# A change to a kernel

A Trainium2 kernel in raw Bass for eight cores. Each change is traced through the code before it is run; then its result is given, and at the end why.

## The inputs

From the reference program:

~~~python
D_MODEL = 1024
BATCH = 8
SEQ = 2048
DEPTH = 4
DEC_BATCH = 32
DEC_SEQ = 64
PAST_LEN = 1024
CHUNK = 64
HEAD_DIM = 64
N_HEADS = 8
KV_HEADS = 2
GROUP = N_HEADS // KV_HEADS
WINDOW = 128
WIN_CHUNKS = WINDOW // CHUNK
ATTN_WIDTH = N_HEADS * HEAD_DIM
KV_WIDTH = KV_HEADS * HEAD_DIM
CONV_DIM = 256
CONV_W = 3
MEM_HEADS = 4
MEM_WIDTH = MEM_HEADS * HEAD_DIM
N_MEM = 256
MIX_WIDTH = ATTN_WIDTH + CONV_DIM + MEM_WIDTH
SPLIT_IDX = [ATTN_WIDTH, ATTN_WIDTH + KV_WIDTH, ATTN_WIDTH + 2 * KV_WIDTH,
             ATTN_WIDTH + 2 * KV_WIDTH + CONV_DIM, ATTN_WIDTH + 2 * KV_WIDTH + 2 * CONV_DIM,
             ATTN_WIDTH + 2 * KV_WIDTH + 3 * CONV_DIM]
IN_WIDTH = ATTN_WIDTH + 2 * KV_WIDTH + 3 * CONV_DIM + MEM_WIDTH
D_FF = ((8 * D_MODEL // 3 + 255) // 256) * 256
EPS = 1e-6
ATTN_SCALE = HEAD_DIM ** -0.5
NEG = -1e30
kernel_name = "hymba_swa_sink_shortconv_memxattn_stream"
def setup_inputs(seed: int = 0) -> dict:
    key = jax.random.key(seed)
    ks = jax.random.split(key, 24)
    f32 = jnp.float32
    nrm = lambda k, shape, scale: jax.random.normal(k, shape, f32) * scale
    gain = lambda k, shape: 1.0 + 0.05 * jax.random.normal(k, shape, f32)
    win_rows = min(WINDOW, PAST_LEN)
    return {
        "x_prompt": nrm(ks[0], (BATCH, SEQ, D_MODEL), 1.0),
        "x_sample": nrm(ks[1], (DEC_BATCH, DEC_SEQ, D_MODEL), 1.0),
        "mem_prompt": nrm(ks[2], (BATCH, N_MEM, D_MODEL), 1.0),
        "cache_win_k": nrm(ks[3], (DEPTH, DEC_BATCH, win_rows, KV_HEADS, HEAD_DIM), 1.0),
        "cache_win_v": nrm(ks[4], (DEPTH, DEC_BATCH, win_rows, KV_HEADS, HEAD_DIM), 1.0),
        "cache_conv": nrm(ks[5], (DEPTH, DEC_BATCH, CONV_W - 1, CONV_DIM), 1.0),
        "cache_mem_k": nrm(ks[6], (DEPTH, DEC_BATCH, N_MEM, MEM_HEADS, HEAD_DIM), 1.0),
        "cache_mem_v": nrm(ks[7], (DEPTH, DEC_BATCH, N_MEM, MEM_HEADS, HEAD_DIM), 1.0),
        "attn_norm_g": gain(ks[8], (DEPTH, D_MODEL)),
        "w_in": nrm(ks[9], (DEPTH, D_MODEL, IN_WIDTH), D_MODEL ** -0.5),
        "q_norm_g": gain(ks[10], (DEPTH, HEAD_DIM)),
        "k_norm_g": gain(ks[11], (DEPTH, HEAD_DIM)),
        "sinks": nrm(ks[12], (DEPTH, N_HEADS), 0.5),
        "conv_w": nrm(ks[13], (DEPTH, CONV_W, CONV_DIM), CONV_W ** -0.5),
        "mem_norm_g": gain(ks[14], (DEPTH, D_MODEL)),
        "w_mem_kv": nrm(ks[15], (DEPTH, D_MODEL, 2 * MEM_WIDTH), D_MODEL ** -0.5),
        "mq_norm_g": gain(ks[16], (DEPTH, HEAD_DIM)),
        "mk_norm_g": gain(ks[17], (DEPTH, HEAD_DIM)),
        "out_norm_g": gain(ks[18], (DEPTH, MIX_WIDTH)),
        "w_out": nrm(ks[19], (DEPTH, MIX_WIDTH, D_MODEL), MIX_WIDTH ** -0.5),
        "ffn_norm_g": gain(ks[20], (DEPTH, D_MODEL)),
        "w_gate_up": nrm(ks[21], (DEPTH, D_MODEL, 2 * D_FF), D_MODEL ** -0.5),
        "w_down": nrm(ks[22], (DEPTH, D_FF, D_MODEL), D_FF ** -0.5),
    }
~~~

## The kernel

This version passes the check below. Parts that the changes do not touch are left out, as marked.

~~~python
import numpy as np
from contextlib import ExitStack
import concourse.bass as bass
import concourse.mybir as mybir
from concourse.bass_utils import run_bass_kernel_spmd
F32 = mybir.dt.float32
BF16 = mybir.dt.bfloat16
AF = mybir.ActivationFunctionType
ALU = mybir.AluOpType
DEPTH = 4
D = 1024
NCORES = 8
NG = 4
T = 576
TP = 512
H = 288
EPS = 1e-6
# ... lines 18 to 24 left out
XBUF = [[0, 1, 2, 3], [4, 5, 6, 7], [8, 9, 0, 1], [2, 3, 4, 5]]
ITEMS = ["w0", "m0", "w1", "w2", "w3", "ws", "m1", "ms"]
NI = len(ITEMS)
BEFORE = [next((t for t in range(s) if ORDER[t] == (ORDER[s][0] - 1, ORDER[s][1])), -1) for s in range(NS)]
MEMSTEP = {1: 1, 3: 2, 5: 3}
INPUTS = ["q0", "cc0", ".q0", "q1", "cx0", ".q1", "q2", "cc1", ".q2", "q3", "cx1", ".q3", "h", "k", "v", ".k", "m0", "cb0", ".m0", "m1", "cb1",
          ".m1"]
FILL = [28, 0, 28, 28, 28, 28, 28, 28, 48, 56]
XSQUARE = (3, 5)
# ... lines 34 to 39 stand in the diff
UPS = ((0, 1), (2, 3))
class Signal:
    def __init__(self, sem, by=1):
        self.sem, self.by, self.n, self.value = sem, by, 0, {}
    def mark(self, *key):
        self.n += self.by
        self.value[key] = self.n
        return self.sem, self.by
    def at(self, *key):
        return self.sem, self.value.get(key, 0)
class Waits:
    def __init__(self, e):
        self.e, self.seen = e, {}
    def wait_ge(self, sem, value):
        if self.e is not None and self.seen.get(sem.name, 0) < value:
            self.seen[sem.name] = value
            self.e.wait_ge(sem, value)
class Nothing:
    def then_inc(self, sem, by):
        return self
    def wait_ge(self, sem, value):
        return self
    def matmul(self, *a, **k):
        return self
    def activation(self, **k):
        return self
    def tensor_tensor(self, **k):
        return self
# ... lines 68 to 75 left out
    def dma_start(self, **k):
        return self
def halves(ap, n=H):
    return ap.rearrange("p (b n) -> p b n", b=2)[:, :, 0:n]
def build_program():
# ... lines 81 to 86 left out
    xT_in = din("xT", [NG, 4, 128, 2 * T])
# ... lines 88 to 118 left out
    with ExitStack() as es:
        def sb(name, shape, dt):
            return es.enter_context(nc.sbuf_tensor(name, shape, dt))
        def signal(name, by=1):
            return Signal(es.enter_context(nc.semaphore(name)), by)
        xp = [sb("x%d" % i, [128, 2, T], F32) for i in range(10)]
        xa = sb("xa", [128, 8, T], BF16)
# ... lines 126 to 128 left out
        kh = sb("kh", [128, T], BF16)
# ... lines 130 to 133 left out
        a_f = sb("a_f", [128, 4, T], F32)
# ... lines 135 to 137 left out
        sq = [sb("sq%d" % i, [128, 2, T], F32) for i in range(2)]
        sqs = [sb("sqs%d" % i, [128, T], BF16) for i in range(2)]
        sqh = sb("sqh0", [128, T], BF16)
        rs = [sb("rs%d" % i, [128, T], F32) for i in range(4)]
# ... lines 142 to 154 left out
        ones1024 = sb("ones1024", [128, 128], BF16)
# ... lines 156 to 159 left out
        mrstd = sb("mrstd", [128, 256], F32)
        act = sb("act", [128, NJ, T], BF16)
        xs = [xa[:].rearrange("p a t -> p (a t)").bitcast(F32)[:, 2 * T * i:2 * T * i + 2 * T].rearrange("p (a t) -> p a t", a=2)
              for i in range(2)]
        ps = [es.enter_context(nc.psum_tensor("ps%d" % i, [128, 1024], F32)) for i in range(4)]
        mm_in, mm_hn, mm_sc, mm_pv = signal("mm_in"), signal("mm_hn"), signal("mm_sc"), signal("mm_pv")
        mm_ns, mm_out, mm_up, mm_dn, mm_mem = signal("mm_ns"), signal("mm_out"), signal("mm_up"), signal("mm_dn"), signal("mm_mem")
        a_uq, a_sqh, a_ln, a_rs, a_v = signal("a_uq"), signal("a_sqh"), signal("a_ln"), signal("a_rs"), signal("a_v")
        a_sq, a_exp, a_dln, a_den, a_silu = signal("a_sq"), signal("a_exp"), signal("a_dln"), signal("a_den"), signal("a_silu")
        a_mem, a_sink, a_cb, a_lift = signal("a_mem"), signal("a_sink"), signal("a_cb"), signal("a_lift")
        v_set, v_uq, v_kf, v_kh, v_stg = signal("v_set"), signal("v_uq"), signal("v_kf"), signal("v_kh"), signal("v_stg")
        v_add, v_sqs, v_xa, v_mx, v_x = signal("v_add"), signal("v_sqs"), signal("v_xa"), signal("v_mx"), signal("v_x")
        v_act, v_pb, v_cb, v_den, v_at = signal("v_act"), signal("v_pb"), signal("v_cb"), signal("v_den"), signal("v_at")
# ... lines 173 to 178 stand in the diff
        st_g, st_p = [signal("st_g%d" % i, 16) for i in range(4)], [signal("st_p%d" % i, 16) for i in range(2)]
        st_y, st_m, st_d = [signal("st_y%d" % i, 16) for i in range(4)], [signal("st_m%d" % i, 16) for i in range(4)], signal("st_d", 16)
# ... lines 181 to 188 stand in the diff
            return gtab[:, l * GL + j: l * GL + j + n]
        def xc(g, c):
            return xp[XBUF[g][c // 2]][:, c % 2, :]
        def xpair(g, i):
            return xp[XBUF[g][i]]
        def mc(c):
            return xp[8 + c // 4][:, c // 2 % 2, 256 * (c % 2):256 * (c % 2) + 256]
        def mpair(i):
            return xp[8 + i // 2][:, i % 2, 0:512]
        def u2(u, n=H):
            return halves(ps[u][:], n)
# ... lines 200 to 238 left out
        def tensor_program(e):
            w = Waits(e)
            free = {}
            def tile(*key, k=8):
                n = place[key]
                width = WD.shape[-1] if key[0] == "dn" else 2048
                w.wait_ge(*ld_w[n % NW].at(n))
                return wb[n % NW][:, 0:width].rearrange("p (k n) -> p k n", k=k)
            def bank(u):
                for b in (u, (u, 0), (u, 1)):
                    if b in free:
                        for sem, value in free[b] if isinstance(free[b], list) else [free[b]]:
                            w.wait_ge(sem, value)
            def half_product(u, b, wv, co, src, si, chunk=None):
                for kc in range(8):
                    if chunk is not None:
                        w.wait_ge(*chunk(kc))
                    m = e.matmul(ps[u][:, 512 * b:512 * b + H], wv[:, kc, co:co + 128], src[:, kc, H * si:H * si + H], start=kc == 0,
                                 stop=kc == 7)
                return m
            def product(u, wv, co, src, sem, by, chunk=None):
                half_product(u, 0, wv, co, src, 0, chunk)
                half_product(u, 1, wv, co, src, 1).then_inc(sem, by)
            def sums(u, ones, src, sem, by, first=True, last=True):
                for si in range(2):
                    m = e.matmul(ps[u][:, 512 * si:512 * si + H], ones[:], src[:, H * si:H * si + H], start=first, stop=last)
                m.then_inc(sem, by)
            def inputs(s):
# ... lines 267 to 272 stand in the diff
                        if s:
                            w.wait_ge(*v_sqs.at(s - 1, "h"))
                            bank(u)
                            sums(u, ones1024, sqs[0], *mm_ns.mark(s - 1, "h"))
                            free[u] = a_ln.at(s - 1, "h")
                        continue
                    if name[0] == ".":
                        w.wait_ge(*a_sqh.at(s, name[1:]))
                        bank(u)
                        sums(u, bd64, sqh, *mm_hn.mark(s, name[1:]))
                        free[u] = a_ln.at(s, name[1:])
                        continue
# ... lines 285 to 290 stand in the diff
                            o = ps[u][:, 128 * tt:128 * tt + 128]
                            for kc in range(8):
                                m = e.matmul(o, xa[:, kc, t0:t0 + 128], wv[:, kc, 128:256], start=kc == 0, stop=kc == 7)
                        m.then_inc(*mm_in.mark(s, name))
                        free[u] = v_stg.at(s, "v")
                    else:
                        product(u, wv, co, xa, *mm_in.mark(s, name), chunk=(lambda kc: v_xa.at(s, kc)) if name == "q0" else None)
                        free[u] = {"q": a_uq, "m": a_uq, "k": v_kf, "cc": a_uq, "cx": v_pb, "cb": a_cb}[name.rstrip("0123")].at(s, name)
                    if s == 0 and name == "cx1":
                        memory(0, 1, 2)
            def memory(l, ua, ub):
                mn = memn(l)
                wv = tile("mem", l, 7)
                bank(ua)
                for c in range(2):
                    for kc in range(8):
                        w.wait_ge(*v_mem.at(l, "n", kc))
                        m = e.matmul(ps[ua][:, 512 * c:512 * c + 256], wv[:, kc, 128 * c:128 * c + 128], mn[kc], start=kc == 0, stop=kc == 7)
                    m.then_inc(*mm_mem.mark(l, "k%d" % c))
                free[ua] = a_mem.at(l, "k1")
                wv = tile("mem", l, 8)
                bank(ub)
                for kt in range(2):
# ... lines 314 to 316 left out
                    m.then_inc(*mm_mem.mark(l, "v%d" % kt))
                free[ub] = a_mem.at(l, "v1")
                bank(ua)
                for c in range(2):
                    w.wait_ge(*a_mem.at(l, "q%d" % c))
                    e.matmul(ps[ua][:, 512 * c:512 * c + 256], bd64[:], sqs[c][:, 0:256], start=True, stop=True).then_inc(
                        *mm_mem.mark(l, "s%d" % c))
                free[ua] = a_mem.at(l, "l1")
            def scores(s, k):
# ... lines 326 to 333 left out
                w.wait_ge(*v_car.at(BEFORE[s]))
# ... lines 335 to 377 left out
            def values(s, k):
                g, l = ORDER[s]
                item = ITEMS[k]
                u = value_bank(s, k)
                bank(u)
                pp = pT[2 * (k % 2):2 * (k % 2) + 2]
                for h in range(2):
                    w.wait_ge(*(v_msk.at(s, k, h) if item in ("w0", "w1", "w2", "w3") else a_exp.at(s, k, h)))
                if item == "ws":
                    w.wait_ge(*ld_c["vc"].at(s))
                    for h in range(2):
                        for kd in range(2):
                            m = e.matmul(ps[u][:, 512 * h:512 * h + 256], vones(4 if kd else 9, h), pTs[h][:, 256 * kd:256 * kd + 256],
                                         start=kd == 0, stop=kd == 1)
                        m.then_inc(*mm_pv.mark(s, k, h))
                elif item == "ms":
                    for i in range(4):
                        w.wait_ge(*ld_mvc[i].at(s))
                    for h in range(2):
                        for c in range(2):
                            for kt in range(2):
                                m = e.matmul(ps[u][:, 512 * h + 64 * c:512 * h + 64 * c + 64], vones(26 + 2 * kt + c, h),
                                             pp[h][:, 0, 128 * c + 64 * kt:128 * c + 64 * kt + 64], start=kt == 0, stop=kt == 1)
                        m.then_inc(*mm_pv.mark(s, k, h))
                elif item[0] == "m":
                    c = int(item[1])
                    w.wait_ge(*v_mem.at(l, "v1"))
                    for h in range(2):
                        for kt in range(2):
                            m = e.matmul(ps[u][:, 512 * h:512 * h + 512], vones(10 + 4 * l + 2 * kt + c, h), pp[h][:, kt, :], start=kt == 0,
                                         stop=kt == 1)
                        m.then_inc(*mm_pv.mark(s, k, h))
                else:
                    p = int(item[1])
                    w.wait_ge(*a_v.at(s))
                    k0 = 0 if 4 * g + p > 0 else 1
                    for h in range(2):
                        for kd in range(k0, 2):
                            vi = p if kd else p - 1 if p else 5 + l
                            m = e.matmul(ps[u][:, 512 * h:512 * h + 512], vones(vi, h), pp[h][:, kd, :], start=kd == k0, stop=kd == 1)
                        m.then_inc(*mm_pv.mark(s, k, h))
                free[u] = [a_dln.at(s, k), v_lift.at(s, k)] if item[0] == "m" else [v_den.at(s, k), a_lift.at(s, k)]
            def down(s):
                free[0, 0] = free[0, 1] = free[0]
                for c in range(8):
                    for si in range(2):
                        for k in range(NJ):
                            if k % 11 == 0:
                                wv = tile("dn", s, c, k // 11, k=11)
# ... lines 427 to 437 left out
            def attention(s):
# ... lines 439 to 452 left out
                for k in range(NI):
# ... lines 454 to 459 left out
                    if k == NI - 2:
                        bank(1)
                        w.wait_ge(*v_sqs.at(s, "a0"))
                        sums(1, ones512, sqs[1], *mm_ns.mark(s, "a0"), last=False)
                        w.wait_ge(*v_sqs.at(s, "a1"))
                        sums(1, ones512, sqs[0], *mm_ns.mark(s, "a1"), first=False)
                        free[1] = a_ln.at(s, "a")
                w.wait_ge(*v_sqs.at(s, "mem"))
# ... lines 468 to 471 left out
            def outputs(s):
                for c in range(8):
                    u = TURN[c % 4]
                    wv = tile("out", s, c // 2)
# ... lines 476 to 483 left out
            def last_outputs():
                s = LAST
                for si in range(2):
                    for c in range(8):
                        b = (8 * si + c) % 7
                        wv = tile("out", s, c // 2)
                        bank((b // 2, b % 2))
                        half_product(b // 2, b % 2, wv, 128 * (c % 2), mx, si, (lambda kc: v_mx.at(s, *(("a", kc) if kc < 4 else (
                            "conv", 1) if kc < 6 else ("mem", kc - 6)))) if c + si == 0 else None).then_inc(*mm_out.mark(s, c, si))
# ... lines 493 to 495 left out
            def last_sums(si):
                w.wait_ge(*v_sqs.at(LAST, "h", si))
                bank((3, 1))
                e.matmul(ps[3][:, 512:512 + H], ones1024[:], sqs[0][:, H * si:H * si + H], start=True, stop=True).then_inc(
                    *mm_ns.mark(LAST, "h", si))
                free[3, 1] = a_ln.at(LAST, "h", si)
            def last_up():
                s = LAST
                for si in range(2):
                    if si:
                        last_sums(1)
                    for j in range(2):
                        wv = tile("up", s, j)
                        for half in range(2):
                            u = UPS[j][half]
                            bank((u, si))
                            m = half_product(u, si, wv, 128 * half, mx, si, (lambda kc: v_mx.at(s, "h", kc, si)) if j + half == 0 else None)
                            if si:
                                m.then_inc(*mm_up.mark(s, j, half))
# ... lines 515 to 526 stand in the diff
                    for half in range(2):
                        u = UPS[j % 2][half]
                        bank(u)
# ... lines 530 to 544 stand in the diff
                if s < LAST:
                    outputs(s)
                    inputs(s + 1)
                else:
                    last_outputs()
                    last_up()
                up(s)
            for _ in down(LAST):
                pass
        def scalar_program(e):
# ... lines 555 to 557 left out
            def ring(key, reader):
                i = turn[0] % 4
                turn[0] += 1
                rs_slot[key] = i
                if i in taken:
                    w.wait_ge(*taken[i])
                taken[i] = reader
                return rs[i]
            def rsqrt(u, key, reader):
                r = ring(key, reader)
                e.activation(out=halves(r[:]), in_=u2(u), func=AF.Ln, bias=EPS).then_inc(*a_ln.mark(*key))
                w.wait_ge(*a_ln.at(*key))
                e.activation(out=r[:], in_=r[:], func=AF.Exp, scale=-0.5).then_inc(*a_rs.mark(*key))
            def square(out, src, *key):
                e.activation(out=out, in_=src, func=AF.Square).then_inc(*a_sq.mark(*key))
            def head(s, name, before=None):
                c = {"q": 0, "m": 4, "c": 6}[name[0]] + int(name[-1])
                w.wait_ge(*mm_in.at(s, name))
                e.activation(out=halves(uq[:, c, :]), in_=u2(bank_of[name]), func=AF.Copy).then_inc(*a_uq.mark(s, name))
                if name[0] != "c":
                    if before is not None:
                        w.wait_ge(*mm_hn.at(s, before))
                    w.wait_ge(*a_uq.at(s, name))
                    e.activation(out=sqh[:], in_=uq[:, c, :], func=AF.Square).then_inc(*a_sqh.mark(s, name))
            def head_norm(s, name):
                w.wait_ge(*mm_hn.at(s, name))
                rsqrt(bank_of["." + name], (s, name), v_stg.at(s, "k") if name == "k" else v_uq.at(s, name))
            def inputs(s):
                sums = [name[1:] for name in INPUTS if name[0] == "."]
                for n, name in enumerate(INPUTS):
                    if name == "h":
                        if s:
                            w.wait_ge(*mm_ns.at(s - 1, "h"))
                            rsqrt(bank_of["h"], (s - 1, "h"), v_mx.at(s - 1, "h", 7))
                    elif name[0] == ".":
                        head_norm(s, name[1:])
                    elif name == "k":
                        w.wait_ge(*v_kf.at(s, "k"))
                        w.wait_ge(*mm_hn.at(s, sums[sums.index("k") - 1]))
                        e.activation(out=sqh[:], in_=kf[:], func=AF.Square).then_inc(*a_sqh.mark(s, "k"))
                    elif name == "v":
                        u = bank_of["v"]
                        w.wait_ge(*mm_in.at(s, "v"))
                        if s:
                            w.wait_ge(*v_car.at(s - 1))
                        e.activation(out=vtok[:, 0:4], in_=ps[u][:, 0:512].rearrange("p (t h n) -> p t h n", t=4, h=2), func=AF.Copy)
                        e.activation(out=vtok[64:128, 4], in_=ps[u][64:128, 512:640].rearrange("p (t n) -> p t n", t=2),
                                     func=AF.Copy).then_inc(*a_v.mark(s))
                    elif name in ("cb0", "cb1"):
                        w.wait_ge(*mm_in.at(s, name))
                        e.activation(out=halves(a_f[:, int(name[2]), :]), in_=u2(bank_of[name]), func=AF.Copy).then_inc(*a_cb.mark(s, name))
                    elif name not in ("cx0", "cx1"):
                        head(s, name, None if name in ("q0", "cc0", "cc1") else sums[sums.index(name) - 1])
                    if n == 0 and s:
                        hsquare(s - 1, 2)
                    if n == H3 and s:
                        w.wait_ge(*v_add.at(s - 1, "h2"))
                        square(sq[0][:], xpair(ORDER[s - 1][0], 3)[:], s - 1, "h3")
                    if name == "cx1" and s == 0:
                        memory(0, 1, 2)
            def memory(l, ua, ub):
                for c in range(2):
                    w.wait_ge(*mm_mem.at(l, "k%d" % c))
                    if l:
                        w.wait_ge(*v_at.at(2 * l - 1, NI - 1))
                    e.activation(out=mst[c], in_=ps[ua][:, 512 * c:512 * c + 256], func=AF.Copy).then_inc(*a_mem.mark(l, "k%d" % c))
                for c in range(2):
                    w.wait_ge(*a_mem.at(l, "k%d" % c))
                    w.wait_ge(*mm_ns.at(2 * l if l else 0, "x1"))
                    e.activation(out=sqs[c][:, 0:256], in_=mst[c], func=AF.Square).then_inc(*a_mem.mark(l, "q%d" % c))
                for kt in range(2):
                    w.wait_ge(*mm_mem.at(l, "v%d" % kt))
                    e.activation(out=mst[2 + kt], in_=ps[ub][:, 512 * kt:512 * kt + 256], func=AF.Copy).then_inc(*a_mem.mark(l, "v%d" % kt))
                for c in range(2):
                    w.wait_ge(*mm_mem.at(l, "s%d" % c))
                    e.activation(out=mrs[c], in_=ps[ua][:, 512 * c:512 * c + 256], func=AF.Ln, bias=EPS).then_inc(*a_mem.mark(l, "l%d" % c))
                for c in range(2):
                    w.wait_ge(*a_mem.at(l, "l%d" % c))
                    e.activation(out=mrs[c], in_=mrs[c], func=AF.Exp, scale=-0.5).then_inc(*a_mem.mark(l, "r%d" % c))
# ... lines 637 to 654 left out
            def weigh(s, k):
# ... lines 656 to 658 left out
                if item[0] == "m":
                    if k > 1:
                        w.wait_ge(*v_at.at(s, k - 2))
# ... lines 662 to 665 left out
                else:
# ... lines 667 to 670 left out
                    w.wait_ge(*v_den.at(s, k))
# ... lines 672 to 675 left out
            def xsquare(s, i):
                w.wait_ge(*x_ready(s, i))
                w.wait_ge(*mm_in.at(s - 1, "cb1"))
                if i > 1:
                    w.wait_ge(*v_add.at(s, "x%d" % (i - 1)))
                square(xs[1 if i == 0 else 0], xpair(ORDER[s][0], i)[:], s, "x%d" % i)
# ... lines 682 to 695 left out
            def attention(s):
# ... lines 697 to 706 left out
                for k in range(NI):
                    if k + 1 < NI:
                        exps(s, k + 1)
                    if s == 0 and k == 0:
                        w.wait_ge(*mm_ns.at(s, "conv"))
                        rsqrt(0, (s, "conv"), v_mx.at(s, "conv", 1))
                    if k == NI - 1:
                        w.wait_ge(*mm_ns.at(s, "a1"))
# ... lines 715 to 717 left out
                    if k == NI - 2:
                        w.wait_ge(*v_at.at(s, ITEMS.index("ws")))
                        w.wait_ge(*v_sqs.at(s, "conv"))
                        square(sq[1][:], a_f[:, 0:2, :], s, "a0")
                        w.wait_ge(*v_add.at(s - 1, "h3"))
# ... lines 723 to 727 left out
                w.wait_ge(*v_at.at(s, NI - 1))
                w.wait_ge(*v_sqs.at(s, "a0"))
# ... lines 730 to 732 left out
                w.wait_ge(*mm_ns.at(s, "mem"))
                rsqrt(2, (s, "mem"), v_mx.at(s, "mem", 1))
            def outputs(s):
                if s < LAST:
                    for c in range(2):
                        xsquare_last(s + 1, c)
                    w.wait_ge(*mm_ns.at(s + 1, "x1"))
# ... lines 740 to 749 left out
            def last_norm():
                s = LAST
                r = ring((s, "h"), v_mx.at(s, "h", 7, 1))
                w.wait_ge(*v_sqs.at(s, "mem"))
                w.wait_ge(*v_sqs.at(s, "a1"))
                w.wait_ge(*mm_in.at(s, "cb1"))
                for si in range(2):
                    t = slice(H * si, H * si + H)
                    for i in range(4):
                        w.wait_ge(*v_x.at("out", s, 2 * i + 1, si))
                        e.activation(out=squares4[i][:, :, t], in_=xpair(ORDER[s][0], i)[:, :, t], func=AF.Square).then_inc(
                            *a_sq.mark(s, "h%d" % i, si))
                    w.wait_ge(*mm_ns.at(s, "h", si))
                    e.activation(out=r[:, t], in_=ps[3][:, 512:512 + H], func=AF.Ln, bias=EPS).then_inc(*a_ln.mark(s, "h", si))
                    w.wait_ge(*a_ln.at(s, "h", si))
                    e.activation(out=r[:, t], in_=r[:, t], func=AF.Exp, scale=-0.5).then_inc(*a_rs.mark(s, "h", si))
            w.wait_ge(*ld_g.at())
# ... lines 767 to 783 stand in the diff
            for s in range(NS):
                attention(s)
                if s < LAST:
                    outputs(s)
                    inputs(s + 1)
                else:
                    last_norm()
                up(s)
        def vector_program(e):
            w = Waits(e)
            def scale(out, in_, col, r, sem, by):
                e.scalar_tensor_tensor(out=out, in0=in_, scalar=col, in1=r, op0=ALU.mult, op1=ALU.mult).then_inc(sem, by)
            def rsb(*key):
                w.wait_ge(*a_rs.at(*key))
                return rs[rs_slot.get(key, 0)]
            def fold(src, o, *key):
                e.tensor_tensor(out=sqs[o][:], in0=src[:, 0, :], in1=src[:, 1, :], op=ALU.add).then_inc(*v_sqs.mark(*key))
            def gather(two, *key):
                e.tensor_tensor(out=two[1][:], in0=two[1][:], in1=two[0][:], op=ALU.add).then_inc(*v_add.mark(*key))
# ... lines 803 to 807 left out
            def inputs(s):
                g, l = ORDER[s]
                for n, name in enumerate(INPUTS):
# ... lines 811 to 818 left out
                    elif name == "k":
                        w.wait_ge(*mm_in.at(s, "k"))
                        w.wait_ge(*st_g[0].at(s - 1))
                        w.wait_ge(*st_g[2].at(s - 1))
                        e.tensor_copy(out=halves(kf[:]), in_=u2(bank_of["k"])).then_inc(*v_kf.mark(s, "k"))
# ... lines 824 to 827 left out
                    elif name == "v":
                        u = bank_of["v"]
                        w.wait_ge(*a_v.at(s))
                        if g == NG - 1:
                            w.wait_ge(*st_g[3].at(s - 2))
                            e.tensor_copy(out=stg[0][:], in_=ps[u][:, 384:512]).then_inc(*v_stg.mark(s, "vp"))
                        w.wait_ge(*st_g[1].at(s - 1))
                        e.tensor_copy(out=stg[1][64:128, :], in_=ps[u][64:128, 512:640]).then_inc(*v_stg.mark(s, "v"))
# ... lines 836 to 840 left out
            def hgather(s, i):
                w.wait_ge(*a_sq.at(s, "h%d" % i))
# ... lines 843 to 990 left out
            def attention(s):
# ... lines 992 to 998 left out
                w.wait_ge(*a_sq.at(s, "conv"))
                w.wait_ge(*mm_ns.at(s - 1, "h"))
                fold(sq[1], 0, s, "conv")
                masks(s, 0)
                for k in range(NI):
# ... lines 1004 to 1017 left out
                    if k == NI - 2:
                        w.wait_ge(*a_sq.at(s, "a0"))
                        w.wait_ge(*mm_ns.at(s, "x1"))
                        fold(sq[1], 1, s, "a0")
                        w.wait_ge(*a_sq.at(s, "a1"))
                        w.wait_ge(*mm_ns.at(s, "conv"))
# ... lines 1024 to 1027 left out
                w.wait_ge(*a_sq.at(s, "mem"))
                w.wait_ge(*mm_ns.at(s, "a0"))
# ... lines 1030 to 1033 left out
                if g < NG - 1:
                    e.tensor_copy(out=kcar[l][:], in_=kh[:, 384:512])
                    e.tensor_copy(out=vcar[l], in_=vtok[:, 3]).then_inc(*v_car.mark(s))
                if more:
                    xgather(s + 1, 2)
# ... lines 1039 to 1042 left out
                if more:
                    w.wait_ge(*v_add.at(s + 1, "x2"))
                    e.tensor_tensor(out=xs[1][:, 0, :], in0=xs[1][:, 0, :], in1=xs[1][:, 1, :], op=ALU.add).then_inc(*v_add.mark(s + 1, "xp"))
                xadds(16)
            def xgather(s, i):
                if i == 1:
                    w.wait_ge(*a_sq.at(s, "x0"))
                w.wait_ge(*a_sq.at(s, "x%d" % i))
                if i > 1:
# ... lines 1052 to 1061 stand in the diff
                w.wait_ge(*a_sq.at(s, "x3", 1))
# ... lines 1063 to 1068 stand in the diff
                w.wait_ge(*mm_in.at(s - 1, "cb1"))
                for c in range(c0, c1):
                    w.wait_ge(*x_ready(s, c // 2))
                    scale(xa[:, c, :], xc(g, c), gcol(l, c), r[:], *v_xa.mark(s, c))
            def hadd(s, c):
                g, l = ORDER[s]
                o = halves(xc(g, c))
                w.wait_ge(*mm_out.at(s, c))
                w.wait_ge(*x_ready(s, c // 2))
                e.tensor_tensor(out=o, in0=u2(TURN[c % 4]), in1=o, op=ALU.add).then_inc(*v_x.mark("out", s, c))
            def outputs(s):
                more = s < LAST
                if more:
                    xfold(s + 1)
# ... lines 1083 to 1090 left out
                w.wait_ge(*a_sq.at(s, "h0"))
                w.wait_ge(*a_sq.at(s, "h1"))
# ... lines 1093 to 1095 left out
            def last_outputs():
                s = LAST
                g, l = ORDER[s]
                for si in range(2):
# ... lines 1100 to 1106 left out
                    w.wait_ge(*v_add.at(s, "h3", si))
                    w.wait_ge(*mm_ns.at(s, "a1"))
                    t = slice(H * si, H * si + H)
                    e.tensor_tensor(out=sqs[0][:, t], in0=sq[1][:, 0, t], in1=sq[1][:, 1, t], op=ALU.add).then_inc(*v_sqs.mark(s, "h", si))
                last_scale(1, 0, 8)
            def last_hadd(c, si):
# ... lines 1113 to 1116 left out
                e.tensor_tensor(out=o, in0=ps[b // 2][:, 512 * (b % 2):512 * (b % 2) + H], in1=o, op=ALU.add).then_inc(
                    *v_x.mark("out", LAST, c, si))
            def last_gather(i, si):
                t = slice(H * si, H * si + H)
                w.wait_ge(*a_sq.at(LAST, "h0", si))
                w.wait_ge(*a_sq.at(LAST, "h%d" % i, si))
                if i > 1:
                    w.wait_ge(*v_add.at(LAST, "h%d" % (i - 1), si))
                e.tensor_tensor(out=sq[1][:, :, t], in0=sq[1][:, :, t], in1=squares4[i][:, :, t], op=ALU.add).then_inc(
                    *v_add.mark(LAST, "h%d" % i, si))
            def last_scale(si, c0, c1):
                g, l = ORDER[LAST]
                t = slice(H * si, H * si + H)
                w.wait_ge(*a_rs.at(LAST, "h", si))
# ... lines 1131 to 1134 left out
            def up(s):
                for j in range(NJ):
# ... lines 1137 to 1140 left out
                    e.tensor_tensor(out=halves(act[:, j, :]), in0=u2(UPS[j % 2][1]), in1=halves(rs[rs_slot.get((s, "silu", j), 0)][:]),
# ... lines 1142 to 1144 left out
            for ones, v in ((ones1024, 1.0 / 1024), (ones512, 1.0 / 512), (ones256, 1.0 / 256)):
                e.memset(ones[:], v)
            e.memset(bd64[:], 0.0).then_inc(*v_set.mark("bd64"))
            e.memset(vall[:, :, 1, :], 1.0)
            for h in range(2):
                e.memset(pTs[h][:], 0.0)
            e.memset(vtok[:, 4], 0.0)
            w.wait_ge(*v_set.at("bd64"))
# ... lines 1153 to 1164 stand in the diff
                convolution(0, part)
            for s in range(NS):
                attention(s)
                if s < LAST:
                    outputs(s)
                    inputs(s + 1)
                else:
# ... lines 1172 to 1175 left out
        def gpsimd_program(e):
            w = Waits(e)
            for n, key in enumerate(tiles):
                if key[0] == "in" and key[2] == 3:
                    caches(e, w, key[1])
                if key[0] == "memn":
                    continue
                src = WD[ORDER[key[1]][1], key[3], key[2]] if key[0] == "dn" else WA[
# ... lines 1184 to 1191 stand in the diff
            w.wait_ge(*mm_pv.at(s - 1, NI - 1, 1))
            e.dma_start(out=kcT[:], in_=kcT_in[l, g]).then_inc(*ld_c["kcT"].mark(s))
            e.dma_start(out=vc, in_=vc_in[l, g].rearrange("p (h n) -> p h n", h=2)).then_inc(*ld_c["vc"].mark(s))
            e.dma_start(out=mkcT[:], in_=mkcT_in[l, g].rearrange("(c p) k -> p c k", p=128)).then_inc(*ld_c["mkcT"].mark(s))
            for i in range(4):
                kt, c = i // 2, i % 2
                e.dma_start(out=mvc[:, i], in_=mvc_in[l, g, 128 * kt:128 * kt + 128, 128 * c:128 * c + 128].rearrange(
                    "p (h n) -> p h n", h=2)).then_inc(*ld_mvc[i].mark(s))
        def sync_program(e):
            w = Waits(e)
            def load_x(g, i):
                b = XBUF[g][i]
                e.dma_start(out=xp[b][:], in_=xT_in[g, i]).then_inc(*ld_x[b].mark(g))
            def heads_out(s):
# ... lines 1206 to 1211 left out
                w.wait_ge(*v_ptl.at(s, 0))
                e.dma_start(out=o_cs[l, :, :, g, :], in_=ptl[0][:]).then_inc(*st_p[0].mark(s))
                if g == NG - 1:
                    w.wait_ge(*v_ptl.at(s, 1))
# ... lines 1216 to 1220 left out
            def memory_out(l):
                for c in range(2):
                    w.wait_ge(*v_mem.at(l, "f%d" % c))
                    e.dma_start(out=o_mk[l, c], in_=mst[c]).then_inc(*st_m[c].mark(l))
                for kt in range(2):
                    w.wait_ge(*a_mem.at(l, "v%d" % kt))
                    e.dma_start(out=o_mv[l, 128 * kt:128 * kt + 128, :], in_=mst[2 + kt]).then_inc(*st_m[2 + kt].mark(l))
            def store_y(s):
                g = ORDER[s][0]
                if g == 0:
                    w.wait_ge(*v_mem.at(DEPTH - 1, "n", 7))
# ... lines 1232 to 1234 left out
                if g < 2:
                    load_x(g + 2, 0)
                    load_x(g + 2, 1)
                for i in range(4):
                    if s == LAST and i == 3:
                        for c, t0, t1, si in ((0, 0, T, 1), (1, 0, H, 0), (1, H, T, 1)):
                            w.wait_ge(*v_x.at("dn", s, 6 + c, si))
                            e.dma_start(out=yT[g, 3, :, T * c + t0:T * c + t1], in_=xpair(g, 3)[:, c, t0:t1]).then_inc(*st_y[3].mark(g, c, si))
                        continue
                    w.wait_ge(*v_x.at("dn", s, 2 * i + 1, 1))
                    e.dma_start(out=yT[g, i], in_=xpair(g, i)[:]).then_inc(*st_y[i].mark(g))
                    if g < 2 and i == 1:
                        for h in range(2):
# ... lines 1248 to 1255 stand in the diff
            memory_out(0)
            for i in range(4):
                load_x(1, i)
            heads_out(0)
            for l in range(L):
                for g in range(NG):
                    e.dma_start(out=o_ks[l, g, :, 0:64], in_=kcT_in[l, g, :, 64:128]).then_inc(*st_d.mark(l, g, 0))
# ... lines 1263 to 1298 left out
def _prep_shared(inp):
# ... lines 1300 to 1325 left out
    def cols(v):
# ... lines 1327 to 1346 left out
def _prep_core(inp, core):
    L = DEPTH
    xp = np.asarray(inp["x_prompt"][core], np.float32)
    xs = np.asarray(inp["x_sample"][4 * core:4 * core + 4], np.float32)
# ... lines 1351 to 1379 left out
    for core in range(NCORES):
# ... lines 1381 to 1395 left out
    for core in range(NCORES):
# ... lines 1397 to 1411 left out
~~~

## The check

Each version is built for the chip and then run in the instruction-level simulator with its race detector on. The run must end, and the outputs must be finite and agree with the reference within bounds. A version can fail by a data race, a semaphore race, a deadlock, NaN or inf, wrong values, a read of memory that it has not written, or a refusal by the build. The simulator fills memory that was never written with NaN and refuses most reads of bytes that still belong to an earlier tile.

## Change 1, to the kernel above

~~~diff
--- before.py
+++ after.py
@@ -34,6 +34,7 @@
 H3 = 3
 HADD = (2, 6)
 XADD = (12, 13, 14)
+FIRST = ("q0", "q1", "cc0")
 SQ_FIRST = False
 CONV = 5
 TURN = (3, 2, 0, 1)
@@ -173,6 +174,7 @@
         v_msk, v_car, v_ptl, v_cnv, v_mem, v_lift = [signal(n) for n in ("v_msk", "v_car", "v_ptl", "v_cnv", "v_mem", "v_lift")]
         ld_w = [signal("ld_w%d" % i, 16) for i in range(NW)]
         ld_x = [signal("ld_x%d" % i, 16) for i in range(10)]
+        ld_h = [signal("ld_h%d" % i, 16) for i in range(4)]
         ld_g, ld_cv, ld_c = signal("ld_g", 16), signal("ld_cv", 16), {k: signal("ld_" + k, 16) for k in ("kcT", "vc", "mkcT")}
         ld_mvc = [signal("ld_mvc%d" % i, 16) for i in range(4)]
         ld_m = [signal("ld_m%d" % i, 16) for i in range(4)]
@@ -181,8 +183,9 @@
         stores = st_g + st_p + st_y + st_m + [st_d]
         signals = [mm_in, mm_hn, mm_sc, mm_pv, mm_ns, mm_out, mm_up, mm_dn, mm_mem, a_uq, a_sqh, a_ln, a_rs, a_v, a_sq, a_exp, a_dln,
                    a_den, a_silu, a_mem, a_sink, a_cb, a_lift, v_lift, v_set, v_uq, v_kf, v_kh, v_stg, v_add, v_sqs, v_xa, v_mx, v_x, v_act, v_pb, v_cb,
-                   v_den, v_at, v_msk, v_car, v_ptl, v_cnv, v_mem, ld_g, ld_cv] + ld_w + ld_x + list(ld_c.values()) + ld_mvc + ld_m + stores
+                   v_den, v_at, v_msk, v_car, v_ptl, v_cnv, v_mem, ld_g, ld_cv] + ld_w + ld_x + ld_h + list(ld_c.values()) + ld_mvc + ld_m + stores
         squares4 = [sq[1], sq[0], xs[0], xs[1]]
+        folds4 = [sqs[0], sqs[1], sqh, kh]
         rs_slot = {}
         bank_of = {name: TURN[i % 4] for i, name in enumerate(INPUTS)}
         def gcol(l, j, n=1):
@@ -267,6 +270,11 @@
                 g, l = ORDER[s]
                 cols = {"q0": (0, 0), "q1": (0, 128), "q2": (1, 0), "q3": (1, 128), "k": (2, 0), "v": (2, 128), "m0": (6, 0),
                         "m1": (6, 128), "cc0": (4, 0), "cc1": (4, 128), "cx0": (5, 0), "cx1": (5, 128), "cb0": (3, 0), "cb1": (3, 128)}
+                if s == 0:
+                    for name in FIRST:
+                        half_product(bank_of[name], 0, tile("in", 0, cols[name][0]), cols[name][1], xa, 0,
+                                     (lambda kc: v_xa.at(0, "h", kc)) if name == "q0" else None)
+                    first_sums(1)
                 for name in INPUTS:
                     u = bank_of[name]
                     if name == "h":
@@ -285,6 +293,12 @@
                     t, co = cols[name]
                     wv = tile("in", s, t)
                     bank(u)
+                    if s == 0 and name in FIRST:
+                        half_product(u, 1, wv, co, xa, 1, (lambda kc: v_xa.at(0, kc)) if name == "q0" else None).then_inc(*mm_in.mark(s, name))
+                        free[u] = a_uq.at(s, name)
+                        if name == "q0":
+                            tokens()
+                        continue
                     if name == "v":
                         for tt in range(5):
                             t0 = 128 * tt if tt < 4 else 448
@@ -515,12 +529,15 @@
                                 free[u] = v_act.at(s, j) if half else a_silu.at(s, j)
             def xsums(s):
                 bank(1)
-                if s == 0:
-                    w.wait_ge(*v_sqs.at(s, "x0"))
-                    sums(1, ones1024, sqs[0], *mm_ns.mark(s, "x0"), last=False)
                 w.wait_ge(*v_sqs.at(s, "x1"))
-                sums(1, ones1024, sqs[1], *mm_ns.mark(s, "x1"), first=s > 0)
+                sums(1, ones1024, sqs[1], *mm_ns.mark(s, "x1"))
                 free[1] = a_ln.at(s, "x")
+            def first_sums(si):
+                for i in range(4):
+                    w.wait_ge(*v_sqs.at(0, "x", i, si))
+                    m = e.matmul(ps[0][:, 512 * si:512 * si + H], ones1024[:], folds4[i][:, H * si:H * si + H], start=i == 0, stop=i == 3)
+                m.then_inc(*mm_ns.mark(0, "x%d" % si))
+                free[0, si] = a_ln.at(0, "x", si)
             def up(s):
                 for j in range(2 if s == LAST else 0, NJ):
                     wv = tile("up", s, j)
@@ -530,15 +547,15 @@
                         product(u, wv, 128 * half, mx, *mm_up.mark(s, j, half), chunk=(lambda kc: v_mx.at(s, "h", kc)) if j + half == 0 else None)
                         free[u] = v_act.at(s, j) if half else a_silu.at(s, j)
             def tokens():
+                bank(0)
                 for i in range(4):
                     w.wait_ge(*a_mem.at("t", i))
                     for j in range(2):
-                        m = e.matmul(ps[1][:, 0:256], ones1024[:], sqs[i % 2][:, 256 * j:256 * j + 256], start=i + j == 0, stop=i + j == 4)
+                        m = e.matmul(ps[0][:, 0:256], ones1024[:], sqs[i % 2][:, 256 * j:256 * j + 256], start=i + j == 0, stop=i + j == 4)
                     m.then_inc(*mm_mem.mark("t", i))
-                free[1] = a_mem.at("tl")
+                free[0] = a_mem.at("tl")
             w.wait_ge(*v_set.at())
-            xsums(0)
-            tokens()
+            first_sums(0)
             inputs(0)
             for s in range(NS):
                 attention(s)
@@ -767,17 +784,23 @@
             for l in range(L):
                 m = e.activation(out=esink[:, 4 * l:4 * l + 4], in_=gcol(l, 42, 4), func=AF.Exp)
             m.then_inc(*a_sink.mark())
-            for i in range(4):
-                xsquare(0, i)
-            w.wait_ge(*mm_ns.at(0, "x1"))
-            rsqrt(1, (0, "x"), v_xa.at(0, 7))
+            r = ring((0, "x"), v_xa.at(0, 7))
+            for si in range(2):
+                t = slice(H * si, H * si + H)
+                for i in range(4):
+                    w.wait_ge(*(ld_x[XBUF[0][i]].at(0) if si else ld_h[i].at()))
+                    e.activation(out=squares4[i][:, :, t], in_=xpair(0, i)[:, :, t], func=AF.Square).then_inc(*a_sq.mark(0, "x", i, si))
+                w.wait_ge(*mm_ns.at(0, "x%d" % si))
+                e.activation(out=r[:, t], in_=ps[0][:, 512 * si:512 * si + H], func=AF.Ln, bias=EPS).then_inc(*a_ln.mark(0, "x", si))
+                w.wait_ge(*a_ln.at(0, "x", si))
+                e.activation(out=r[:, t], in_=r[:, t], func=AF.Exp, scale=-0.5).then_inc(*a_rs.mark(0, "x", si))
             for i in range(4):
                 w.wait_ge(*ld_m[i].at())
                 if i > 1:
                     w.wait_ge(*mm_mem.at("t", i - 2))
                 e.activation(out=sqs[i % 2][:, 0:512], in_=mpair(i), func=AF.Square).then_inc(*a_mem.mark("t", i))
             w.wait_ge(*mm_mem.at("t", 3))
-            e.activation(out=mrstd[:], in_=ps[1][:, 0:256], func=AF.Ln, bias=EPS).then_inc(*a_mem.mark("tl"))
+            e.activation(out=mrstd[:], in_=ps[0][:, 0:256], func=AF.Ln, bias=EPS).then_inc(*a_mem.mark("tl"))
             w.wait_ge(*a_mem.at("tl"))
             e.activation(out=mrstd[:], in_=mrstd[:], func=AF.Exp, scale=-0.5).then_inc(*a_mem.mark("tr"))
             inputs(0)
@@ -1052,10 +1075,6 @@
                     w.wait_ge(*v_add.at(s, "x%d" % (i - 1)))
                 gather(xs, s, "x%d" % i)
             def xfold(s):
-                if s == 0:
-                    w.wait_ge(*a_sq.at(s, "x3"))
-                    fold(xs[0], 1, s, "x1")
-                    return
                 w.wait_ge(*a_sq.at(s, "x3", 0))
                 w.wait_ge(*v_add.at(s, "xp"))
                 e.tensor_tensor(out=xs[1][:, 0, :], in0=xs[1][:, 0, :], in1=xs[0][:, 0, :], op=ALU.add).then_inc(*v_add.mark(s, "x3"))
@@ -1063,6 +1082,19 @@
                 w.wait_ge(*v_add.at(s, "x3"))
                 w.wait_ge(*mm_ns.at(s - 1, "mem"))
                 e.tensor_tensor(out=sqs[1][:], in0=xs[1][:, 0, :], in1=xs[0][:, 1, :], op=ALU.add).then_inc(*v_sqs.mark(s, "x1"))
+            def first_folds(si):
+                t = slice(H * si, H * si + H)
+                for i in range(4):
+                    w.wait_ge(*a_sq.at(0, "x", i, si))
+                    e.tensor_tensor(out=folds4[i][:, t], in0=squares4[i][:, 0, t], in1=squares4[i][:, 1, t], op=ALU.add).then_inc(
+                        *v_sqs.mark(0, "x", i, si))
+            def first_scale(si):
+                t = slice(H * si, H * si + H)
+                w.wait_ge(*a_rs.at(0, "x", si))
+                r = rs[rs_slot.get((0, "x"), 0)]
+                for c in range(8):
+                    w.wait_ge(*(ld_x[XBUF[0][c // 2]].at(0) if si else ld_h[c // 2].at()))
+                    scale(xa[:, c, t], xc(0, c)[:, t], gcol(0, c), r[:, t], *(v_xa.mark(0, c) if si else v_xa.mark(0, "h", c)))
             def xscale(s, c0, c1):
                 g, l = ORDER[s]
                 r = rsb(s, "x")
@@ -1153,12 +1185,10 @@
             e.memset(bd64[0:64, 0:64], 1.0 / 64)
             e.memset(bd64[64:128, 64:128], 1.0 / 64).then_inc(*v_set.mark())
             w.wait_ge(*ld_g.at())
-            xgather(0, 1)
-            xgather(0, 2)
-            w.wait_ge(*v_add.at(0, "x2"))
-            fold(xs[1], 0, 0, "x0")
-            xfold(0)
-            xscale(0, 0, 8)
+            first_folds(0)
+            first_scale(0)
+            first_folds(1)
+            first_scale(1)
             memory_tokens(0)
             inputs(0)
             for part in (4, 5):
@@ -1184,8 +1214,8 @@
                     key[1] if key[0] == "mem" else ORDER[key[1]][1], key[2] + {"in": 0, "mem": 0, "out": 9, "up": 13}[key[0]]]
                 if n >= NW:
                     w.wait_ge(*emptied(n - NW))
-                if n == 0:
-                    w.wait_ge(*ld_x[XBUF[0][2]].at(0))
+                if n < 2:
+                    w.wait_ge(*(ld_x[XBUF[0][2]].at(0) if n else ld_h[3].at()))
                 e.dma_start(out=wb[n % NW][:, 0:src.shape[-1]], in_=src).then_inc(*ld_w[n % NW].mark(n))
         def caches(e, w, s):
             g, l = ORDER[s]
@@ -1248,8 +1278,12 @@
                             w.wait_ge(*st_y[h].at(g))
                             load_x(g + 2, 2 + h)
             e.dma_start(out=gtab[:], in_=gtab_in).then_inc(*ld_g.mark())
-            for i in range(4):
-                load_x(0, i)
+            for si in range(2):
+                t = slice(H * si, H * si + H)
+                for i in range(4):
+                    b = XBUF[0][i]
+                    e.dma_start(out=xp[b][:, :, t], in_=xT_in[0, i].rearrange("p (a t) -> p a t", a=2)[:, :, t]).then_inc(
+                        *(ld_x[b].mark(0) if si else ld_h[i].mark()))
             for i in range(4):
                 e.dma_start(out=mpair(i), in_=memT_in[i]).then_inc(*ld_m[i].mark())
             e.dma_start(out=cv[:], in_=cv_in).then_inc(*ld_cv.mark())
~~~

### Trace

1. Hunks, in the diff's order.
   - Constants: `FIRST = ("q0", "q1", "cc0")`.
   - Semaphores: four `ld_h`, added to `signals`.
   - `folds4 = [sqs[0], sqs[1], sqh, kh]`, bf16 [128, 576] each.
   - Tensor `inputs`: half-0 products of FIRST for s = 0, then `first_sums(1)`. In the name loop, half-1 products, then `tokens()` after q0.
   - `xsums` loses its s == 0 arm. New `first_sums(si)` on `ps[0]`, columns 512·si to 512·si+288.
   - `tokens` moves from `ps[1]` to `ps[0]`, with a `bank(0)`.
   - Scalar: the prologue squares, Ln and Exp run once per half, with squares going to `squares4[i][:, :, t]`.
   - Vector: `xfold` loses its s == 0 arm. New `first_folds` and `first_scale` replace the prologue gathers, folds and `xscale(0, 0, 8)`.
   - Gpsimd: weight load 0 waits for `ld_h[3]`, load 1 for `ld_x[2]`.
   - Sync: x of group 0 loads in two column halves, first on `ld_h`, then on `ld_x`.

2. PSUM banks. `bank_of` is TURN = (3,2,0,1) by index, so q0 (0) gets 3, cc0 (1) gets 2, .q0 (2) gets 0 and q1 (3) gets 1. The early halves write columns 0:288 of `ps[3]`, `ps[1]` and `ps[2]`, all unused until then. `first_sums` uses only `ps[0]`, with half 0 in its first 2 KiB bank and half 1 in its second. Can `first_sums(1)` collide with the scalar Ln of half 0? No: they sit in different banks, and the PSUM page makes a collision a matter of one bank and quadrant. Each accumulation opens with `start` at its first matmul and no other group shares its bank meanwhile. `tokens` calls `bank(0)`, which waits on `free[0, 0]` and `free[0, 1]`, the two `a_ln` values. Closed.

3. Semaphore values. `v_xa` counts 1..8 for (0,"h",c) and 9..16 for (0,c), so q0's half-1 chunks wait for 9..16. `mm_ns` gets "x0" then "x1", and the key (0,"x1") that `memory` on scalar uses is still marked. `ld_h[i]` and `ld_x[b]` each carry one DMA of 16 here, so no two loads in flight share one. No semaphore fault is visible.

4. Deadlock. Could the early products hold everything up? Tensor's order is `first_sums(0)`, three half products, `first_sums(1)`, q0 half 1, tokens. Half products need `v_xa` 1..8, from `first_scale(0)`, which needs `a_rs(0,"x",0)`, which needs `mm_ns` "x0". Their weight tiles wait only for x loads, as far as the printed lines show; how `place` numbers the tiles is left out. Half 1 of the statistics then waits for `first_sums(1)`, which tensor reaches. No cycle shows.

5. `folds4` lifetimes. `sqs` is rewritten by scalar's token squares after scalar waited for `mm_ns` "x0" and "x1". `sqh` follows the same waits. `kh` is rewritten by vector later, after `a_rs(0,"x",1)`, itself after scalar's wait on "x1". Half 1's folds write columns 288:576 while `first_sums(0)` reads 0:288. All disjoint or ordered.

6. `squares4 = [sq[1], sq[0], xs[0], xs[1]]`. What memory are the last two? The printed definition is `xs = [xa[:].rearrange("p a t -> p (a t)").bitcast(F32)[:, 2 * T * i:2 * T * i + 2 * T]...`. They are a view of `xa`, the very buffer that `first_scale` writes. In bf16 units along a partition, `xs[0][:, a, t]` covers 2·(576a + t) and the next one.
   - Half 0, t 0..287: a = 0 covers bf16 0..575, which is all of `xa` chunk 0; a = 1 covers 1152..1727, chunk 2.
   - Half 1, t 288..575: a = 0 covers 576..1151, chunk 1; a = 1 covers 1728..2303, chunk 3.
   - `xs[1]` likewise: half 0 in chunks 4 and 6, half 1 in chunks 5 and 7.
   So a column half of the squares is not a column half of `xa`: a half of fp32 columns is a whole bf16 chunk.

7. Half 0 on its own. `first_scale(0)` writes `xa[:, c, 0:288]` for c = 0..7. The half-0 squares in chunks 0, 2, 4, 6 are read by `first_folds(0)`, and the scale waits for `a_rs(0,"x",0)`, which depends on `mm_ns` "x0" and through it on all four `v_sqs(0,"x",i,0)`. Those bytes are free by then.

8. Half 1 against that scale. After the Exp of half 0, scalar runs
   `w.wait_ge(*(ld_x[XBUF[0][i]].at(0) if si else ld_h[i].at()))`
   and the Square into `squares4[i][:, :, t]`. For i = 0 and 1 the target is `sq[1]` and `sq[0]`, harmless. For i = 2 it writes chunks 1 and 3 whole, for i = 3 chunks 5 and 7 whole. The only wait is for the load. Vector meanwhile runs `first_scale(0)` after the same Exp, with c = 1 writing `xa[:, 1, 0:288]`, bf16 576..863, waiting only on `a_rs(0,"x",0)` and `ld_h[0]`. Does any line order scalar's square of i = 2 with vector's c = 1 or c = 3? Scalar's next wait on another engine's progress is `mm_ns.at(0, "x1")`, after all four squares. Vector's next wait on scalar is `a_sq.at(0, "x", 0, 1)`, in `first_folds(1)`, after the scale. Neither comes between the pair, so two writes of the same bytes are unordered.

9. Tensor is also involved. The early q0 product reads `xa[:, kc, 0:288]` after `v_xa.at(0, "h", kc)`. For kc = 1, 3, 5, 7 those bytes are what scalar's half-1 squares write, with no wait by scalar on the product. That is a second unordered pair.

10. Would any order be right? If the squares land last, chunk 1 holds fp32 squares where normalised bf16 is expected. If the scale lands last, `first_folds(1)` reads squares with half their words replaced. Moreover `first_scale(1)` writes only columns 288:576, so nothing restores the lost half. The values would be wrong under either order too, but the unordered pair is met when the accesses are made, before any output is compared.

11. Operands elsewhere. The loads through `rearrange("p (a t) -> p a t", a=2)[:, :, t]` keep partitions in dim 0. The Ln reads 288 contiguous PSUM fp32 and the folds write bf16 in SBUF. Nothing there is refused.

12. Weighing. Steps 2 to 5 and 11 close. Step 8 is certain on every schedule, because no semaphore path joins scalar's half-1 squares of i = 2, 3 to vector's half-0 scale of chunks 1, 3, 5, 7. Step 9 repeats it with tensor, and the wrong values of step 10 come later. The forecast is a data race in `xa`, through its view `xs`.

Verdict before the run: it fails with a data race (chance of passing: 3 in 100).

### Result

The version failed with a data race.

~~~text
RaceCondition: Single-core race (core 0)
WRITE(xa) without proper synchronization with prior op WRITE(xa) which is Activation instruction #13, but this WRITE is only synchronized with Activation instructions through #10.
Prior Instruction I-28466 : ACT Activation out=[dt.float32@xa_set+288:[[2304, 128], [576, 2], [1, 288]]] in=[dt.float32@x2_set+288:[[1152, 128], [576, 2], [1, 288]], 0, 1, 0] func=ActivationFunctionType.Square  update:S[a_sq]++1
Current Instruction I-33086 : DVE TensorScalarPtr out=[dt.bfloat16@xa_set+576:[[4608, 128], [1, 288]]] in=[dt.float32@x0_set+576:[[1152, 128], [1, 288]], dt.float32@gtab_sb_set+1:[[184, 128], [1, 1]], dt.float32@rs0_set:[[576, 128], [1, 288]]] op0=AluOpType.mult reverse0=False op1=AluOpType.mult reverse1=False apply_transpose=False is_tensor_scalar_addr=False is_scalar_tensor_tensor=True is_tensor_tensor_scan=False negate_second_output=False  update:S[v_xa]++1
~~~

## Trying a fix

Step 8 found this fault. Activation #13 is the half-1 Square of `x2` into `xs[0]`, starting at fp32 288 of `xa`. The current write is `first_scale(0)` on `xa` from bf16 576, synchronized only through Activation #10. The squares need storage outside `xa`; `a_f` has the needed size and is still unused.

~~~diff
--- before.py
+++ after.py
@@ -186,4 +186,5 @@
                    v_den, v_at, v_msk, v_car, v_ptl, v_cnv, v_mem, ld_g, ld_cv] + ld_w + ld_x + ld_h + list(ld_c.values()) + ld_mvc + ld_m + stores
         squares4 = [sq[1], sq[0], xs[0], xs[1]]
+        first4 = [sq[1], sq[0], a_f[:, 0:2, :], a_f[:, 2:4, :]]
         folds4 = [sqs[0], sqs[1], sqh, kh]
         rs_slot = {}
@@ -790,5 +791,5 @@
                 for i in range(4):
                     w.wait_ge(*(ld_x[XBUF[0][i]].at(0) if si else ld_h[i].at()))
-                    e.activation(out=squares4[i][:, :, t], in_=xpair(0, i)[:, :, t], func=AF.Square).then_inc(*a_sq.mark(0, "x", i, si))
+                    e.activation(out=first4[i][:, :, t], in_=xpair(0, i)[:, :, t], func=AF.Square).then_inc(*a_sq.mark(0, "x", i, si))
                 w.wait_ge(*mm_ns.at(0, "x%d" % si))
                 e.activation(out=r[:, t], in_=ps[0][:, 512 * si:512 * si + H], func=AF.Ln, bias=EPS).then_inc(*a_ln.mark(0, "x", si))
@@ -1087,5 +1088,5 @@
                 for i in range(4):
                     w.wait_ge(*a_sq.at(0, "x", i, si))
-                    e.tensor_tensor(out=folds4[i][:, t], in0=squares4[i][:, 0, t], in1=squares4[i][:, 1, t], op=ALU.add).then_inc(
+                    e.tensor_tensor(out=folds4[i][:, t], in0=first4[i][:, 0, t], in1=first4[i][:, 1, t], op=ALU.add).then_inc(
                         *v_sqs.mark(0, "x", i, si))
             def first_scale(si):
~~~

No prologue square touches `xa` any more, which closes the pairs of steps 8 and 9 and the overwrites of step 10. No count or allocation changes. Scalar writes `a_f` again for `cb0` only after `mm_ns` "x1", hence after every fold has read it. The remaining risks are a left-out alias of `a_f`, the order of the weight tiles behind the early products, and a left-out wait that relied on a removed mark. Chance of passing: 83 in 100.

The patched version passed the check.

The pass confirms that the prologue squares no longer meet the scale of `xa`; the patched version was not run on a chip. The patch cures the fault: it adds no wait and keeps the split into halves. It gives up only that `a_f` serves as scratch in the prologue. That `a_f` was still unused rested in part on left-out lines. `last_norm` keeps the `xs` view behind its wait for `mm_in` "cb1", so no other place shows a need.

## Why change 1 failed

The rule that decides the case is that two engines' accesses to the same bytes, at least one of them a write, need a semaphore path between them, whichever view names the bytes. The Trainium skill's architecture page calls unsynced concurrent access to the same memory a real hazard. Before the change, `xscale(0, 0, 8)` followed the single `a_rs` that came after all four squares had been folded and summed. On a chip (not run) either order loses data: normalised x or squares.

The trace in hindsight. The forecast was right. Step 6's byte map and step 8's missing wait decided it, and both hold. Step 4 leans on the left-out `place`, and step 5's later `kh` writer is left out too. Step 9's second pair, tensor's early q0 product against the same squares, follows from the printed code, but the message does not name it; the patched version lacks it, since its squares leave `xa`. Step 10's wrong values were not seen in a run.

To carry over. When a prologue is split into column halves, map every bitcast view in bytes: half of a float32 view can cover whole bf16 chunks that the other half's consumers already write, so check for a wait between them.
